# A change to a kernel

A Trainium2 kernel in Tile. Each change is traced through the code before it is run; then its result is given, and at the end why.

## The inputs

From the reference program:

~~~python
D_MODEL = 2048
BATCH = 1
SEQ = 256
DEPTH = 1
PLE_DIM = 256
D_MIX = D_MODEL
MLSTM_HEADS = 4
MLSTM_HEAD_DIM = (D_MIX // 2) // MLSTM_HEADS
MLSTM_WIDTH = MLSTM_HEADS * MLSTM_HEAD_DIM
MLSTM_CHUNK = 64
FOX_HEADS = 8
FOX_HEAD_DIM = (D_MIX - MLSTM_WIDTH) // FOX_HEADS
FOX_WIDTH = FOX_HEADS * FOX_HEAD_DIM
FOX_BLOCK = 128
D_FF = ((8 * D_MODEL // 3 + 255) // 256) * 256
CONV_WIDTH = 3
EPS = 1e-6
IN_SIZES = (MLSTM_WIDTH, MLSTM_WIDTH, MLSTM_WIDTH, MLSTM_WIDTH, MLSTM_HEADS, MLSTM_HEADS,
            FOX_WIDTH, FOX_WIDTH, FOX_WIDTH, FOX_HEADS)
IN_TOTAL = sum(IN_SIZES)
kernel_name = "hymba_style_mlstm_fox_convffn_ple"
_drawn_inputs = setup_inputs
def setup_inputs(seed: int = 0) -> dict:
    key = jax.random.key(seed)
    ks = jax.random.split(key, 20)
    nrm = jax.random.normal
    f32 = jnp.float32
    x = nrm(ks[0], (BATCH, SEQ, D_MODEL), f32)
    p = nrm(ks[1], (DEPTH, BATCH, SEQ, PLE_DIM), f32)
    mix_norm_g = 1.0 + 0.02 * nrm(ks[2], (DEPTH, D_MODEL), f32)
    w_in = nrm(ks[3], (DEPTH, D_MODEL, IN_TOTAL), f32) * D_MODEL ** -0.5
    m_i_bias = 0.1 * nrm(ks[4], (DEPTH, MLSTM_HEADS), f32)
    m_f_bias = jnp.linspace(3.0, 6.0, MLSTM_HEADS, dtype=f32)[None, :] + 0.01 * nrm(ks[5], (DEPTH, MLSTM_HEADS), f32)
    mlstm_gate_bias = jnp.concatenate([m_i_bias, m_f_bias], axis=-1)
    mlstm_out_g = 1.0 + 0.02 * nrm(ks[6], (DEPTH, MLSTM_WIDTH), f32)
    fox_q_g = 1.0 + 0.02 * nrm(ks[7], (DEPTH, FOX_HEAD_DIM), f32)
    fox_k_g = 1.0 + 0.02 * nrm(ks[8], (DEPTH, FOX_HEAD_DIM), f32)
    fox_f_bias = jnp.linspace(1.0, 5.0, FOX_HEADS, dtype=f32)[None, :] + 0.01 * nrm(ks[9], (DEPTH, FOX_HEADS), f32)
    w_out = nrm(ks[10], (DEPTH, D_MIX, D_MODEL), f32) * D_MIX ** -0.5
    ffn_norm_g = 1.0 + 0.02 * nrm(ks[11], (DEPTH, D_MODEL), f32)
    w_up = nrm(ks[12], (DEPTH, D_MODEL, 2 * D_FF), f32) * D_MODEL ** -0.5
    conv_w = nrm(ks[13], (DEPTH, CONV_WIDTH, D_FF), f32) * CONV_WIDTH ** -0.5
    conv_b = 0.02 * nrm(ks[14], (DEPTH, D_FF), f32)
    w_down = nrm(ks[15], (DEPTH, D_FF, D_MODEL), f32) * D_FF ** -0.5
    ple_norm_g = 1.0 + 0.02 * nrm(ks[16], (DEPTH, D_MODEL), f32)
    w_ple_gate = nrm(ks[17], (DEPTH, D_MODEL, D_MODEL), f32) * D_MODEL ** -0.5
    w_ple_proj = nrm(ks[18], (DEPTH, PLE_DIM, D_MODEL), f32) * PLE_DIM ** -0.5
    return {"x": x, "p": p, "mix_norm_g": mix_norm_g, "w_in": w_in,
            "mlstm_gate_bias": mlstm_gate_bias, "mlstm_out_g": mlstm_out_g,
            "fox_q_g": fox_q_g, "fox_k_g": fox_k_g, "fox_f_bias": fox_f_bias,
            "w_out": w_out, "ffn_norm_g": ffn_norm_g, "w_up": w_up, "conv_w": conv_w,
            "conv_b": conv_b, "w_down": w_down, "ple_norm_g": ple_norm_g,
            "w_ple_gate": w_ple_gate, "w_ple_proj": w_ple_proj}
def setup_inputs(seed=0):
    import zlib
    import numpy as np
    out = dict(_drawn_inputs(seed))
    spreads = {}
    factors = {'mlstm_out_g': 7.57,
     'fox_q_g': 8.0,
     'fox_k_g': 8.0,
     'ffn_norm_g': 4.192,
     'conv_b': 5.95,
     'ple_norm_g': 8.0}
    for name, (base, spread) in spreads.items():
        noise = np.random.default_rng([zlib.crc32(name.encode()), seed]).standard_normal(out[name].shape)
        drawn = base * np.exp(spread * noise) if base else spread * noise
        out[name] = __import__('jax').numpy.asarray(drawn.astype(out[name].dtype))
    for name, factor in factors.items():
        out[name] = (out[name] * factor).astype(out[name].dtype)
    return out
~~~

## The kernel

This version passes the check below. Parts that the changes do not touch are left out, as marked.

~~~python
from collections import deque
from contextlib import ExitStack
import concourse.bass as bass
import concourse.tile as tile
from concourse import mybir
from concourse._compat import with_exitstack
from concourse.masks import make_identity
F32 = mybir.dt.float32
F32R = mybir.dt.float32r
AF = mybir.ActivationFunctionType
ALU = mybir.AluOpType
AX = mybir.AxisListType
P = 128
S = 256
NT = S // P
D = 2048
KD = D // P
PLE = 256
MH, MD = 4, 256
FH, FD = 8, 128
FF = 5632
KF = FF // P
EPS = 1e-6
BIG = 1e30
C_MQ, C_MK, C_MV, C_MO, C_MI = 0, 1024, 2048, 3072, 4096
FOX_GROUPS = (512, 512, 416, 416, 408, 416, 408)
GATED = 1032
BLK = 1024
RAW, PARTS = 4, 4
AHEAD_SPLIT = 3
RAW_FFN = 2
PARTS_FFN = 1
QF = 24
SEVEN = ((3, 5, 7), (13, 15, 17))
ONCE = (7,)
S_UP = (0,)
S_OUT = (4, 5)
UP_ORDER = (4, (5,))
PAD = 112
# ... lines 40 to 46 left out
):
    nc = tc.nc
    act, dve, pe, pool = nc.scalar, nc.vector, nc.tensor, nc.gpsimd
    cp = ctx.enter_context(tc.tile_pool(name="const", bufs=1))
    sm = ctx.enter_context(tc.tile_pool(name="small", bufs=1))
    bp = ctx.enter_context(tc.tile_pool(name="big", bufs=1))
    wp = ctx.enter_context(tc.tile_pool(name="w", bufs=3))
    ps = ctx.enter_context(tc.tile_pool(name="ps", bufs=4, space=bass.MemoryType.PSUM))
    def bank(tag, name):
        return ps.tile([P, 512], F32, tag=tag, name=name)
    def f32(ap):
        return ap.bitcast(F32)
    act.preload_act_table_set("natural_log_exp_and_others")
    g1 = cp.tile([16, P], F32, name="g1")
    act.dma_start(out=g1, in_=mix_norm_g[0].rearrange("(k c) -> k c", c=P))
    pool.memset(bp.tile([P, PAD], F32, name="pad")[:, 0:1], 0.0)
    xs = bp.tile([P, NT, D], F32, name="xs")
    xv = x[0].rearrange("(t p) d -> p t d", p=P)
    ones = cp.tile([P, P], F32, name="ones")
# ... lines 66 to 69 left out
    ident = cp.tile([P, P], F32, name="ident")
    make_identity(nc, ident)
    neghalf = cp.tile([P, NT * FH], F32, name="neghalf")
    pool.memset(neghalf, -0.5)
    vrows = cp.tile([42, P], F32, name="vrows")
# ... lines 75 to 78 left out
    gbias = cp.tile([P, 16], F32, name="gbias")
    pool.dma_start(out=gbias[:, 0:8], in_=mlstm_gate_bias[0][None, :].broadcast_to([P, 8]))
    pool.dma_start(out=gbias[:, 8:16], in_=fox_f_bias[0][None, :].broadcast_to([P, 8]))
    vT = cp.tile([P, 42], F32, name="vT")
    g_fqk = cp.tile([P, 1], F32, name="g_fqk")
    g_mix = cp.tile([P, 16], F32, name="g_mix")
    g_ffn, g_ple, g_ml = vT[:, 0:16], vT[:, 16:32], vT[:, 32:40]
    g_fq, g_fk = vT[:, 40:41], vT[:, 41:42]
    def gains(dst, rows, n):
        bk = bank("aux", "gT")
        pe.transpose(bk[:, :n], rows, ident[:n, :n])
        dve.tensor_copy(dst, bk[:, :n])
    gains(g_mix, g1, 16)
    cT = cp.tile([P, 4 * KF], F32, name="cT")
    def load_conv(mp):
        def gen():
            cs = mp.tile([P, 512], F32, tag="qk", name="cs", bufs=2)
            act.dma_start(out=cs[0:88, 0:128], in_=conv_w[0, 0:2].rearrange("w (k c) -> (w k) c", c=P))
            act.dma_start(out=cs[0:44, 128:256], in_=conv_w[0, 2].rearrange("(k c) -> k c", c=P))
            act.dma_start(out=cs[44:88, 128:256], in_=conv_b[0].rearrange("(k c) -> k c", c=P))
            yield 3
            bk = bank("aux", "cTp")
            for i in range(2):
                pe.transpose(bk[:, i * 88 : (i + 1) * 88], cs[0:88, i * P : (i + 1) * P], ident[:88, :88])
            dve.tensor_copy(cT, bk[:, :176])
            yield
        side.append(gen())
    def split_T(dst, src, scale=None):
        hi, lo = dst[..., 0:256], dst[..., 256:512]
        if scale is None:
            act.copy(hi, src)
            dve.tensor_sub(lo, src, f32(hi))
        else:
            act.activation(hi, src, AF.Copy, scale=scale)
            dve.scalar_tensor_tensor(out=lo, in0=src, scalar=scale, in1=f32(hi),
                                     op0=ALU.mult, op1=ALU.subtract)
    def transpose_x(dst, k0, g):
        for k in (k0, k0 + 1):
            bk = bank("aux", f"xT{k}")
            for t in range(NT):
                pe.transpose(bk[:, t * P : (t + 1) * P], xs[:, t, k * P : (k + 1) * P], ident)
            split_T(dst[:, k, :], bk[:, 0:256], scale=g[:, k : k + 1])
    def sumsq(ssq, c, n):
        for t in range(NT):
            junk = sm.tile([P, 512], F32, tag="junk", name="junk")[:, :n]
            act.activation(junk, xs[:, t, c * n : (c + 1) * n], AF.Square, accum_out=ssq[:, t, c : c + 1])
    def rsqrt_mean(dst, src, n):
        w = src.shape[1]
        v = sm.tile([P, 16], F32, tag="rs_v", name="rs_v", bufs=2)
        dve.tensor_scalar(v[:, :w], src, 1.0 / n, EPS, op0=ALU.mult, op1=ALU.add)
        pool.tensor_tensor(out=dst, in0=v[:, :w], in1=neghalf[:, :w], op=ALU.pow)
    def rstd_of(ssq, name):
        tot = sm.tile([P, NT], F32, name=f"tot_{name}")
        dve.tensor_reduce(out=tot, in_=ssq, axis=AX.X, op=ALU.add)
        r = sm.tile([P, NT], F32, name=f"rstd_{name}")
        rsqrt_mean(r, tot, D)
        return r
    last = {}
    def traced():
        return nc.cur_bb.bb.instructions[-1]
    side = deque()
    turn, clock, asleep = [0], [0], {}
    def pull(n):
        clock[0] += 1
        flush = n > 10 ** 3
        while n > 0 and side:
            awake = [job for job in side if flush or asleep.get(id(job), 0) <= clock[0]]
            if not awake:
                return
# ... lines 148 to 158 left out
        def __init__(self, fn, srcs=(), split=None, frees=(), prep=None, load=None):
            self.fn, self.srcs, self.split, self.frees = fn, srcs, split, frees
            self.prep, self.load, self.raws = prep, load, []
    more_parts = {}
    def halves(raw, w):
        extra = more_parts.get("pool")
        n = more_parts["n"] = more_parts.get("n", -1) + 1
        src = wp if extra is None or n % (PARTS + PARTS_FFN) < PARTS else extra
        bufs = PARTS if src is wp else PARTS_FFN
        hi = src.tile([P, BLK], F32R, tag="hi", name="hi", bufs=bufs)
        lo = src.tile([P, BLK], F32R, tag="lo", name="lo", bufs=bufs)
        act.copy(hi[:, :w], raw[:, :w])
        last["hi"] = traced()
        dve.tensor_sub(lo[:, :w], raw[:, :w], f32(hi[:, :w]))
        return hi, lo
    def run_stream(steps, pulls, more, ramp=False, more_halves=False):
# ... lines 175 to 185 left out
        def load():
            nonlocal nl
            while nl < len(loads) and (nl < ring or freed[nl - ring]):
                st, i = loads[nl]
                if i == 0 and st.load is not None:
                    st.load()
                src = st.srcs[i]
                kb, n = src.shape[1], src.shape[2]
                if nl % ring < RAW:
                    raw = wp.tile([P, BLK], F32, tag="raw", name=f"raw{nl}", bufs=RAW)
                else:
                    raw = more.tile([P, BLK], F32, tag="raw", name=f"raw{nl}", bufs=RAW_FFN)
# ... lines 198 to 216 left out
    def wsrc(w, k0, kb, c0, n):
        return w[0, k0 * P : (k0 + kb) * P, c0 : c0 + n].rearrange("(k p) n -> p k n", p=P)
    def token_group(w, korder, actT, c0, n, finish, tag="mm", prep=None, load=None, halved=False):
# ... lines 220 to 225 left out
        for bi, (k0, kb) in enumerate(starts):
            def fn(hi, lo, bi=bi, k0=k0):
# ... lines 228 to 231 left out
                final = bi == len(starts) - 1
                if halved and bi == len(starts) - 2:
                    st["kept"] = [(k0, hi, lo)]
                    return
                for t, c, e, bk in st["b"]:
                    for k, h, l in (st.get("kept", []) if final else []) + [(k0, hi, lo)]:
                        for i in range(h.shape[1]):
                            a = actT()
                            a = a(k + i) if callable(a) else a[:, k + i, :]
                            ah, al = a[:, t * P : (t + 1) * P], a[:, 256 + t * P : 256 + (t + 1) * P]
                            first = bi == 0 and i == 0
                            last = final and k == k0 and i == h.shape[1] - 1
                            pe.matmul(bk[:, : e - c], ah, h[:, i, c:e], start=first, stop=False)
                            pe.matmul(bk[:, : e - c], ah, l[:, i, c:e], start=False, stop=False)
# ... lines 246 to 248 left out
            def split(raws, kb=kb):
                return [v[:, : kb * n].rearrange("p (k n) -> p k n", k=kb) for v in halves(raws[0], kb * n)]
            pair = k0 % 2 == 0
            st_ = Step(fn, [wsrc(w, k0, kb, c0, n)], split, prep=pair and prep and (lambda k0=k0: prep(k0)) or None,
                       load=pair and load and (lambda k0=k0: load(k0)) or None)
            st_.frees = [(st_, 0)]
            blocks.append(st_)
        return blocks
    def quad_group(src, seq, unit, tags, mid, end):
        st, steps, todo = {}, [], []
        opened = {}
        def add(ops, srcs=(), split=None, frees=(), after=None):
            step = Step(None, srcs, split, frees)
            n0 = len(todo)
            todo.extend(ops)
            def fn(hi, lo):
                for n in range(n0, len(todo)):
                    if n >= n0 + len(ops):
                        break
                    bk, key, h = todo[n]
                    if bk not in st:
                        st[bk] = bank(tags[bk[0] == "Q"], f"qg{bk}")
                    ah, al = unit(*key)
                    cols = slice(h * 512, (h + 1) * 512)
                    first = all(t[0] != bk for t in todo[:n])
                    final = all(t[0] != bk for t in todo[n + 1 :])
                    pe.matmul(st[bk], ah, hi[:, cols], start=first, stop=False)
                    pe.matmul(st[bk], ah, lo[:, cols], start=False, stop=False)
                    pe.matmul(st[bk], al, hi[:, cols], start=False, stop=final)
                    if final and bk[0] == "D":
                        end(int(bk[1]) - 1, int(bk[2]) - 1, st[bk])
                if after is not None:
                    after()
            step.fn = fn
            steps.append(step)
            return step
        nclose = [sum(kind == "c2" for kind, _ in seq)]
        def closed():
            nclose[0] -= 1
            if nclose[0] == 0:
                mid(st)
        for kind, p in seq:
            if kind == "R":
                p, i = divmod(p, 2)
                ops = [(f"D{t + 1}{n + 1}", (p, f"{t + 1}{i + 1}"), n) for n in range(2) for t in range(NT)]
                step = add(ops, [src(2 * p + i)], lambda raws: halves(raws[0], BLK))
                step.frees = [(step, 0)]
            elif kind == "o1":
                opened[p] = step = add([("D12", (p, "E3"), 1), ("D11", (p, "12"), 0)], [src(2 * p), src(2 * p + 1)],
                                       lambda raws: halves(raws[1], BLK))
            elif kind == "o2":
                def split(_, step=opened[p]):
                    r0, r1 = step.raws
                    hl = halves(r0, 512)
                    for dst, oth in ((r0[:, 0:512], r0[:, 512:1024]), (r0[:, 512:1024], r1[:, 512:1024]),
                                     (r1[:, 512:1024], r0[:, 0:512]), (r1[:, 0:512], r1[:, 512:1024])):
                        dve.tensor_add(dst, dst, oth)
                    return hl
                add([("Q1", (p, "11"), 0)], split=split)
            elif kind == "c1":
                add([("Q5", (p, "E5"), 0), ("Q7", (p, "E7"), 1)],
                    split=lambda _, step=opened[p]: halves(step.raws[0], BLK), frees=[(opened[p], 0)])
            else:
                add([("Q6", (p, "E6"), 1), ("D21", (p, "22"), 0)],
                    split=lambda _, step=opened[p]: halves(step.raws[1], BLK), frees=[(opened[p], 1)], after=closed)
        return steps
    def spare(i, name):
        n = (1024, 1024, 2048)[i]
        return bp.tile([P, n], F32, tag=f"spare{i}", name=name)
    def temps(i, name="t"):
        v = spare(i, name)
        return v[:, 0:512], v[:, 512:1024]
    turns = [0]
    def tags():
        turns[0] ^= 1
        return ("aux", "mm") if turns[0] else ("mm", "aux")
    def seven_sums(x, a, e):
        a = a.rearrange("p (k s) -> p k s", k=2)
        e = e.rearrange("p (e s) -> p e s", e=4)
        dve.tensor_add(a, f32(x[:, :, 0:256]), f32(x[:, :, 256:512]))
        a11, a12, a21, a22 = a[:, 0, 0:128], a[:, 1, 0:128], a[:, 0, 128:256], a[:, 1, 128:256]
        for dst, p0, p1 in ((e[:, 1], a21, a22), (e[:, 3], a21, a11), (e[:, 2], a11, e[:, 1]),
                            (e[:, 0], a12, e[:, 2])):
            dve.tensor_sub(dst, p0, p1)
        return e
    def weave(rs, ss, head, between):
        r = deque(("R", 2 * p + i) for p in rs for i in range(2))
        seq = [r.popleft() for _ in range(head)]
        for p, n in zip(ss, between):
            for kind, m in (("o1", n // 3), ("o2", n - n // 3 - 1), ("c1", 0), ("c2", 1)):
                seq.append((kind, p))
                seq.extend(r.popleft() for _ in range(m))
        return seq + list(r)
    def sum_mid(c):
        def f(st):
            xc = [[xs[:, t, (c + n) * 512 : (c + n + 1) * 512] for n in range(2)] for t in range(NT)]
            a, b = temps(0)
            act.copy(a, st["Q1"])
            dve.tensor_add(xc[0][0], st["Q1"], xc[0][0])
            dve.tensor_sub(b, st["Q6"], a)
            dve.tensor_add(a, st["Q5"], b)
            dve.tensor_add(b, st["Q7"], b)
            dve.tensor_add(xc[0][1], xc[0][1], a)
            dve.tensor_add(a, st["Q7"], a)
            dve.tensor_sub(xc[1][0], xc[1][0], b)
            dve.tensor_add(xc[1][1], xc[1][1], a)
        return f
    dp = ctx.enter_context(tc.tile_pool(name="rows", bufs=1, space=bass.MemoryType.DRAM))
    apool = ctx.enter_context(tc.tile_pool(name="acts", bufs=1))
    aT = {}
    def new_aT(name):
        aT["cur"] = apool.tile([P, KD, 512], F32R, tag="aT", name=name)
        return aT["cur"]
    all_k = list(range(0, KD, 2))
    with tc.tile_pool(name="mix", bufs=1) as mp:
        early = mp.tile([P, 5, 768], F32, tag="cat0", name="early")
        turnL = mp.tile([P, 2, 768], F32, tag="cat1", name="turnL")
        cats = {}
        def cat(k):
            n = k // 8
            if n not in cats:
                cats[n] = mp.tile([P, 8, 512], F32R, tag=f"cat{n}", name=f"cat{n}")
            return cats[n][:, k % 8]
        tri = mp.tile([P, P], F32, name="tri")
# ... lines 373 to 375 left out
        mk_q = mp.tile([P, 3 * P], F32, name="mk_q")
        mk_k = mp.tile([P, 3 * P], F32, name="mk_k")
# ... lines 378 to 384 left out
        ssq1 = sm.tile([P, NT, 8], F32, name="ssq1")
        r1 = {}
        def load_x(k0):
            cols = slice(k0 * P, (k0 + 2) * P)
            nc.sync.dma_start(out=xs[:, :, cols], in_=xv[:, :, cols])
        def rows():
            yield 2
            gains(vT, vrows, 42)
            dve.tensor_mul(g_fqk, g_fq, g_fk)
        def prep_x(k0):
            transpose_x(hT, k0, g_mix)
            if k0 >= 4:
                with tc.issue_after(last["hi"]):
                    sumsq(ssq1, k0 // 2 - 2, 256)
            if k0 == KD - 2:
                sumsq(ssq1, 6, 256)
                sumsq(ssq1, 7, 256)
                r1["t"] = rstd_of(ssq1, "mix")
                side.append(rows())
        def zbuf():
            return mp.tile([P, NT * GATED], F32, tag="zb", name="zb", bufs=3)
        z = {}
        gates = sm.tile([P, NT, 16], F32, name="gates")
        def evac(dst, c0, n, func=AF.Copy):
            def f(t, b):
                act.activation(dst()[:, t, c0 : c0 + n], b[:, :n], func, scale=r1["t"][:, t : t + 1])
            return f
        def get(name):
            def f():
                if name not in z:
                    z[name] = zbuf()[:, 0:2048].rearrange("p (t c) -> p t c", t=NT)
                return z[name]
            return f
        def after(f, *jobs):
            def h(t, b):
                f(t, b)
                if t == NT - 1:
                    for j in jobs:
                        j()
            return h
        def zhalves(name):
            return z[name][:, 0:2048].rearrange("p (c t d) -> p c t d", c=2, t=NT)
        def fox_part(c0, c1):
            for name, a0, n in (("mi", 0, 8), ("fq", 8, 512), ("fq", 520, 512), ("fk", 1032, 512), ("fk", 1544, 512),
# ... lines 429 to 432 left out
                if name == "mi":
                    dst = lambda t: gates[:, t, 0:8]
                elif name == "ff":
                    dst = lambda t: gates[:, t, 8:16]
                else:
                    def dst(t, name=name, i=i - a0, j=j - a0, c=(a0 - 8) // 512 % 2):
                        if name not in z:
                            z[name] = zbuf()
                        if name == "fv":
                            return z[name][:, t * 1024 + i : t * 1024 + j]
                        return zhalves(name)[:, c, t, i:j]
                yield i - c0, j - c0, dst
        def fox_evac(c0, c1):
            parts = list(fox_part(c0, c1))
            def f(t, b):
                for i, j, dst in parts:
                    act.activation(dst(t), b[:, i:j], AF.Copy, scale=r1["t"][:, t : t + 1])
            return f
        ready = set()
        def fox_norm(name):
            def gen():
                zz = zhalves(name)
                moved = []
                ss = sm.tile([P, 2, NT, 4], F32, name=f"ss_{name}")
                for c in range(2):
                    for t in range(NT):
                        for f in range(4):
                            junk = sm.tile([P, 512], F32, tag="junk", name="junk")[:, :FD]
# ... lines 461 to 463 left out
                r = sm.tile([P, NT * FH], F32, name=f"r_{name}")
                rsqrt_mean(r, ss.rearrange("p c t f -> p (c t f)"), FD)
                yield
                for c in range(2):
# ... lines 468 to 470 left out
                    if c == 0:
                        T = mp.tile([P, 1536], F32, tag="wt", name="fsq")[:, :1024]
                    else:
                        T = spare(0, "fsq1")
                    T = T.rearrange("p (j g r) -> p j g r", j=4, g=8)
# ... lines 476 to 481 left out
                    yield from squares(flat, T)
                    if name == "fq" and c == 1:
                        for n, (Y, w) in enumerate(moved):
                            yield 3 * n
# ... lines 486 to 489 left out
        def squares(flat, T):
            for i in range(4):
                for j in range(4):
                    nc.sync.dma_start(out=flat[32 * j : 32 * j + 32, 256 * i : 256 * i + 256],
                                      in_=T[32 * i : 32 * i + 32, j].rearrange("p g r -> p (g r)"))
                    yield
        g, sent = {}, {}
        def gate_math():
            def gen():
# ... lines 499 to 501 left out
                t = [sm.tile([P, NT, 12], F32, name=f"gt{i}") for i in range(5)]
# ... lines 503 to 512 left out
                lf = sm.tile([P, NT, 12], F32, name="lf")
# ... lines 514 to 519 left out
                Fs = sm.tile([P, NT, 12], F32, name="Fs")
                dve.tensor_copy(Fs, bk[:, 0:24].rearrange("p (t c) -> p t c", t=NT))
                yield
                aF = sm.tile([P, NT, 12], F32, name="aF")
# ... lines 524 to 528 left out
                aFT = mp.tile([12, S], F32, name="aFT")
                dve.tensor_copy(aFT, bk[:12, :S])
                rows = dp.tile([16, 384], F32, name="rows")
# ... lines 532 to 534 left out
                M = mp.tile([4, S], F32, name="M")
# ... lines 536 to 542 left out
                m = sm.tile([P, NT, 4], F32, name="m")
                dve.tensor_add(m, Fs[:, :, 0:4], bk[:, 0:8].rearrange("p (t c) -> p t c", t=NT))
                em = sm.tile([P, NT, 4], F32, name="em")
# ... lines 546 to 549 left out
        def row_bcast(h, flat):
            v = flat.rearrange("p (e c) -> p e c", e=2)
            nc.sync.dma_start(out=flat,
                              in_=g["rows"].rearrange("h c -> (h c)")[None, h * 384 : (h + 2) * 384].broadcast_to([P, 768]))
            return v
        def fox_heads():
            bias, fetched = {}, {}
            def fetch(h0):
                bias[h0] = row_bcast(8 + h0, early[:, h0 // 2])
                fetched[h0] = clock[0]
            def first():
                while "em" not in g:
                    yield 1
                for h0 in (0, 2, 4, 6):
                    fetch(h0)
                    yield
            side.append(first())
            def gen(pairs):
                while "em" not in g or len(ready) < 2:
                    yield 1
                T = turnL[:, pairs[0] // 2].rearrange("p (j g r) -> p j g r", j=4, g=6)
# ... lines 571 to 574 left out
                for h0 in pairs:
                    while h0 not in bias or clock[0] < fetched[h0] + 3:
                        yield 1
                    L = bias[h0]
# ... lines 579 to 585 left out
                    mn = sm.tile([P, 2, NT], F32, tag="mn", name="mn", bufs=2)
# ... lines 587 to 598 left out
                    rs = sm.tile([P, 2, NT], F32, tag="rs", name="rs", bufs=2)
# ... lines 600 to 603 left out
                    rr = sm.tile([P, 2, NT], F32, tag="rr", name="rr", bufs=2)
# ... lines 605 to 621 left out
                for h0 in pairs:
                    if clock[0] < sent[h0] + 3:
                        yield sent[h0] + 3 - clock[0]
                    W = bias[h0].rearrange("p e c -> p (e c)").rearrange("p (i e c r) -> p e c i r", i=4, e=2, c=3)
# ... lines 626 to 639 left out
        def qk_evac(name, grp, done=None):
            def f(t, b):
                key = name, grp
                if t == 0:
                    if key == ("mq", 1):
                        qkT["second"] = spare(2, "qkT1")
                    m = int(name == "mk")
                    T = qkT["second"][:, m * 1024 : m * 1024 + 1024] if grp else spare(m, f"{name}T0")
                    qkT[key] = T.rearrange("p (f t r) -> p f t r", f=4, t=NT)
                    qkT["sq", key] = mp.tile([P, 1536], F32, tag="wt", name="sq")[:, :1024].rearrange(
                        "p (j f t r) -> p j f t r", j=4, f=4, t=NT)
                T = qkT["sq", key]
                zz = mp.tile([P, 512], F32, tag="qk", name="zz", bufs=2)
                act.activation(zz, b, AF.Copy, scale=r1["t"][:, t : t + 1])
                dve.transpose(T[:, :, :, t].rearrange("p j f r -> p f j r"), zz.rearrange("p (f j c) -> p f j c", f=4, j=4))
                if t == NT - 1:
                    side.appendleft(spread(qkT[key], T, done, name == "mq"))
            return f
        def spread(dst, T, done, runs):
            for i in range(4):
                for j in range(4):
                    rows, src = slice(32 * j, 32 * j + 32), T[32 * i : 32 * i + 32, j]
                    if runs:
                        nc.sync.dma_start(out=dst[rows].rearrange("p f t r -> p (f t r)")[:, 256 * i : 256 * i + 256],
                                          in_=src.rearrange("p f t r -> p (f t r)"))
                    else:
                        nc.sync.dma_start(out=dst[rows, :, :, 32 * i : 32 * i + 32], in_=src)
                    if j % 2 == 1:
                        yield
            if done is not None:
                done()
        WT = {}
        def mlstm_scores():
            def gen():
                while "em" not in g:
                    yield 1
                wt = mp.tile([P, 1536], F32, tag="wt", name="wt")
                for h in range(MH):
                    if h % 2 == 0:
                        Ds = row_bcast(h, early[:, 4])
                        yield 3
                    Dp = Ds[:, h % 2]
                    aF = g["aF"]
                    dve.scalar_tensor_tensor(out=Dp[:, 0:256], in0=Dp[:, 0:256], scalar=aF[:, 0, h : h + 1],
                                             in1=mk_k[:, 0:256], op0=ALU.subtract, op1=ALU.add)
                    dve.scalar_tensor_tensor(out=Dp[:, 256:384], in0=Dp[:, 256:384], scalar=aF[:, 1, h : h + 1],
                                             in1=mk_k[:, 256:384], op0=ALU.subtract, op1=ALU.add)
                    act.activation(Dp, Dp, AF.Exp, scale=-1.0)
                    yield
                    sb = bank("aux", "msc")
                    mq, mk = qkT["mq", h // 2], qkT["mk", h // 2]
                    mq = mq.rearrange("p f t r -> p (f t r)").rearrange("p (i f t r) -> p f t i r", i=4, f=4, t=NT)
                    for i in range(2):
                        f = 2 * (h % 2) + i
                        pe.matmul(sb[:, 0:256], mk[:, f, 0], mq[:, f], start=i == 0, stop=i == 1)
                    for i in range(2):
                        f = 2 * (h % 2) + i
                        pe.matmul(sb[:, 256:384], mk[:, f, 1], mq[:, f, 1], start=i == 0, stop=i == 1)
                    W = wt[:, h * 384 : (h + 1) * 384]
                    dve.scalar_tensor_tensor(out=W, in0=sb[:, 0:384], scalar=MD ** -0.5, in1=Dp,
                                             op0=ALU.mult, op1=ALU.mult)
                    WT[h] = W
                    yield
            side.append(gen())
        ha = {}
        def mlstm_out():
            def gen():
                zv = z["mv"]
                for h in range(MH):
                    while h not in WT:
                        yield 1
                    W = WT[h]
                    obs = []
                    for t in range(NT):
                        ob = bank("aux", "mob")
                        for s in range(t + 1):
                            lhs = W[:, (0, 128, 256)[t + s] : (0, 128, 256)[t + s] + 128]
                            pe.matmul(ob[:, 0:257], lhs, zv[:, s, h * 258 : h * 258 + 257],
                                      start=s == 0, stop=s == t)
                        obs.append(ob)
                    yield
                    dn = sm.tile([P, NT], F32, tag="dn", name="dn", bufs=2)
                    hq = sm.tile([P, NT], F32, tag="hq", name="hq", bufs=2)
                    for t in range(NT):
                        dve.tensor_copy(dn[:, t : t + 1], obs[t][:, 256:257])
                    dve.scalar_tensor_tensor(out=dn, in0=dn, scalar=-1.0, in1=dn, op0=ALU.mult, op1=ALU.max)
                    dve.tensor_max(dn, dn, g["em"][:, :, h])
                    dve.reciprocal(dn, dn)
                    for t in range(NT):
                        hs = zv[:, t, h * 258 : h * 258 + MD]
                        act.activation(hs, obs[t][:, 0:256], AF.Copy, scale=dn[:, t : t + 1])
                        junk = sm.tile([P, 512], F32, tag="junk", name="junk")[:, :MD]
                        act.activation(junk, hs, AF.Square, accum_out=hq[:, t : t + 1])
                    rh = sm.tile([P, NT], F32, tag="rh", name=f"rh{h}", bufs=4)
                    rsqrt_mean(rh, hq, MD)
                    ha[h] = rh
                    yield
            side.append(gen())
        def mlstm_gate(heads):
            def gen():
                zo, zv = z["mo"], z["mv"]
                while heads[1] not in ha or len(WT) < MH or len(sent) < 5:
                    yield 1
                h4, T, Y = spare(2, "hag")[:, 0:1024], spare(0, "hsq"), spare(1, "hsy")
                for n, h in enumerate(heads):
                    for t in range(NT):
                        dve.scalar_tensor_tensor(out=h4[:, 512 * n + 256 * t : 512 * n + 256 * t + MD],
                                                 in0=zv[:, t, h * 258 : h * 258 + MD], scalar=ha[h][:, t : t + 1],
                                                 in1=zo[:, t, h * MD : (h + 1) * MD], op0=ALU.mult, op1=ALU.mult)
                    yield
                T4 = T.rearrange("p (j g r) -> p j g r", j=4, g=8)
                dve.transpose(T4.rearrange("p j g r -> p g j r"), h4.rearrange("p (g j r) -> p g j r", g=8, j=4))
                yield
                for i in range(4):
                    for j in range(4):
                        nc.sync.dma_start(out=Y[32 * j : 32 * j + 32, 256 * i : 256 * i + 256],
                                          in_=T4[32 * i : 32 * i + 32, j].rearrange("p g r -> p (g r)"))
                    yield 1
                yield 3
                V = Y.rearrange("p (b h t i r) -> p h i t b r", b=4, h=2, t=NT, i=2)
                for n, h in enumerate(heads):
                    for i in range(2):
                        hi, lo = (cat(2 * h + i)[:, e * 256 : (e + 1) * 256].rearrange("p (t b r) -> p t b r", t=NT, b=4)
                                  for e in range(2))
                        gain = g_ml[:, 2 * h + i : 2 * h + i + 1]
                        act.activation(hi, V[:, n, i], AF.Copy, scale=gain)
                        for t in range(NT):
                            dve.scalar_tensor_tensor(out=lo[:, t], in0=V[:, n, i, t], scalar=gain, in1=f32(hi[:, t]),
                                                     op0=ALU.mult, op1=ALU.subtract)
                    yield
            side.append(gen())
        def mv_evac(grp):
            def f(t, b):
                if "mv" not in z:
                    z["mv"] = zbuf().rearrange("p (t c) -> p t c", t=NT)
                    ov = z["mv"].rearrange("p t (h c) -> p t h c", h=MH)[:, :, :, 256:257]
                    pool.memset(ov, 1.0)
                dst = z["mv"][:, t, grp * 516 : (grp + 1) * 516].rearrange("p (h c) -> p h c", h=2)
                act.activation(dst[:, :, 0:256], b.rearrange("p (h c) -> p h c", h=2), AF.Copy,
                               scale=r1["t"][:, t : t + 1])
            return f
        blocks = []
        def add(c0, n, finish, **kw):
            blocks.extend(token_group(w_in, all_k, lambda: hT, c0, n, finish, **kw))
        c0 = 0
        for i, n in enumerate(FOX_GROUPS):
            jobs = {2: [lambda: fox_norm("fq")], 4: [lambda: fox_norm("fk")], 6: [gate_math, fox_heads]}.get(i, [])
            kw = dict(prep=prep_x, load=load_x) if i == 0 else {}
            add(C_MI + c0, n, after(fox_evac(c0, c0 + n), *jobs), **kw)
            c0 += n
        for c in range(2):
            add(C_MQ + c * 512, 512, qk_evac("mq", c))
        for c in range(2):
            add(C_MK + c * 512, 512, qk_evac("mk", c, mlstm_scores if c == 1 else None))
        for c in range(2):
            f = mv_evac(c)
            add(C_MV + c * 512, 512, after(f, mlstm_out) if c == 1 else f)
        for c in range(2):
            f = evac(get("mo"), c * 512, 512, AF.Sigmoid)
            jobs = [lambda c=c: mlstm_gate((2 * c, 2 * c + 1))] + ([lambda: load_conv(mp), lambda: side.append(cat_sums())] if c == 0 else [])
            add(C_MO + c * 512, 512, after(f, *jobs))
        ssq2 = sm.tile([P, NT, 4], F32, name="ssq2")
        def resid(c, ssq, dst, gain, room, nt):
            st = {}
            def f(t, b):
                xc = xs[:, t, c * 512 : (c + 1) * 512]
                dve.tensor_add(xc, b, xc)
                if t == 0:
                    st["T"], st["Y"] = room()
                dve.transpose(st["T"][:, :, 4 * t : 4 * t + 4].rearrange("p j f r -> p f j r"),
                              xc.rearrange("p (f j r) -> p f j r", f=4, j=4))
                if t == NT - 1:
                    (side if c < nt else late).append(turned(c, st["T"], st["Y"], dst, gain, dst is not get_x2T))
                    sumsq(ssq, c, 512)
            return f
        late = []
        def turned(c, T, Y, dst, gain, ffn):
            if c == 3 or c == 1 and not ffn:
                yield 4
            for n in range(16):
                i, j = divmod(n, 4)
                nc.sync.dma_start(out=Y[32 * j : 32 * j + 32, :, 32 * i : 32 * i + 32], in_=T[32 * i : 32 * i + 32, j])
                if ffn and c < 2:
                    yield
                elif j == 3:
                    yield 1
            yield 3
            for f in range(4):
                k = 4 * c + f
                hi, lo = (dst()[:, k, e * 256 : (e + 1) * 256].rearrange("p (t q) -> p t q", t=NT) for e in range(2))
                src = Y.rearrange("p (t f) q -> p t f q", t=NT)[:, :, f]
                act.activation(hi, src, AF.Copy, scale=gain[:, k : k + 1])
                dve.scalar_tensor_tensor(out=lo, in0=src, scalar=gain[:, k : k + 1], in1=f32(hi),
                                         op0=ALU.mult, op1=ALU.subtract)
                if f % 2 == 1:
                    yield
        def zb_room():
            v = mp.tile([P, NT * GATED], F32, tag="zb", name="turn", bufs=3)
            return (v[:, 0:1024].rearrange("p (j g r) -> p j g r", j=4, g=8),
                    v[:, 1024:2048].rearrange("p (g q) -> p g q", g=8))
        def spare_room(c):
            T, Y = (spare(0, "turn"), spare(1, "turn")) if c == 3 else (lambda v: (v[:, 0:1024], v[:, 1024:2048]))(spare(2, "turn"))
            return T.rearrange("p (j g r) -> p j g r", j=4, g=8), Y.rearrange("p (g q) -> p g q", g=8)
        x2T = {}
        def get_x2T():
            if "t" not in x2T:
                x2T["t"] = new_aT("x2T")
            return x2T["t"]
        catE = {}
        def cat_sums():
            while "done" not in sent or len(ha) < MH:
                yield 1
            t = catE["t"] = mp.tile([P, 6, 256], F32R, tag="wt", name="catE")
            for n, p in enumerate(S_OUT):
                k = 2 * p - 8
                e = seven_sums(cats[1][:, k : k + 2], *(mp.tile([P, 512], F32, tag="qk", name="ce", bufs=2) for _ in range(2)))
                yield
                w = t[:, 3 * n : 3 * n + 3].rearrange("p u (e s) -> p u e s", e=2)
                v3 = cats[1][:, k].rearrange("p (e s) -> p e s", e=2)[:, :, -128:]
                act.copy(w[:, :, 0], e[:, 1:4])
                act.copy(v3[:, 0], e[:, 0])
                dve.tensor_sub(w[:, :, 1], e[:, 1:4], f32(w[:, :, 0]))
                dve.tensor_sub(v3[:, 1], e[:, 0], f32(v3[:, 0]))
                yield
            catE["done"] = True
        def cat_unit(p, name):
            if name in ("E5", "E6", "E7"):
                v = catE["t"][:, 3 * S_OUT.index(p) + "567".index(name[1])]
                return v[:, 0:128], v[:, 128:256]
            t, i = (1, 0) if name == "E3" else (int(name[0]) - 1, int(name[1]) - 1)
            v = cat(2 * p + i)
            return v[:, t * P : (t + 1) * P], v[:, 256 + t * P : 256 + (t + 1) * P]
        def out_end(c):
            done = [resid(c + n, ssq2, get_x2T, g_ffn, zb_room if c == 0 else lambda n=n: spare_room(2 + n), 2)
                    for n in range(2)]
            return lambda t, n, b: done[n](t, b)
        for c in (0, 2):
            seq = weave((6,7,0,1,2,3), S_OUT, 6, (2, 3))
            cols = w_out[0][:, c * 512 : (c + 2) * 512].rearrange("k (h n) -> k h n", h=2)
            grp = quad_group(lambda k, cols=cols: cols[k * P : (k + 1) * P], seq, cat_unit, tags(), sum_mid(c), out_end(c))
            if c == 0:
                st = grp[seq.index(("R", 4))]
                st.fn = lambda hi, lo, fn=st.fn: (pull(10 ** 6), fn(hi, lo))
            blocks.extend(grp)
        run_stream(blocks, 2, mp, ramp=True)
        pull(10 ** 6)
    with tc.tile_pool(name="ffn", bufs=1) as fp:
        uT = fp.tile([P, QF, 512], F32R, name="uT")
        uE = fp.tile([P, 10, 256], F32R, name="uE")
        in_seven = {p: i for ps_ in SEVEN for i, p in enumerate(ps_)}
        rstd2 = rstd_of(ssq2, "ffn")
        halo = [fp.tile([P, 4, NT, 4, 2], F32, name=f"halo{i}") for i in range(2)]
        for h in halo:
            pool.memset(h, 0.0)
        sq = {}
        def sq_tile(name):
            return spare(2, name).rearrange("p (a j t f r) -> p a j t f r", a=2, j=4, t=NT, f=4)
        x2 = aT["cur"]
        x2E = fp.tile([P, len(S_UP), 4, 256], F32R, name="x2E")
        def x2_sums():
            yield from late[1]
            for i, p in enumerate(S_UP):
                e = seven_sums(x2[:, 2 * p : 2 * p + 2, :], *temps(0))
                yield
                h = x2E[:, i].rearrange("p u (e s) -> p u e s", e=2)
                act.copy(h[:, :, 0], e)
                dve.tensor_sub(h[:, :, 1], e, f32(h[:, :, 0]))
                yield
        def x2_unit(p, name):
            if name[0] == "E":
                v = x2E[:, S_UP.index(p), "3567".index(name[1])]
                return v[:, 0:128], v[:, 128:256]
            t, k = int(name[0]) - 1, 2 * p + int(name[1]) - 1
            return x2[:, k, t * P : (t + 1) * P], x2[:, k, 256 + t * P : 256 + (t + 1) * P]
        nr = sm.tile([P, NT], F32, name="nr")
        dve.tensor_scalar_mul(nr, rstd2, -1.0)
        comb = {}
        def up_mid(q):
            def f(st):
                (t11, t12), (t21, t22) = temps(0), temps(1)
                act.copy(t22, st["Q1"])
                act.activation(t11, st["Q1"], AF.Copy, scale=rstd2[:, 0:1])
                dve.tensor_sub(t21, st["Q6"], t22)
                dve.tensor_add(t12, st["Q5"], t21)
                dve.tensor_add(t21, st["Q7"], t21)
                dve.tensor_add(t22, st["Q7"], t12)
                for v, r in ((t12, rstd2[:, 0:1]), (t21, nr[:, 1:2]), (t22, rstd2[:, 1:2])):
                    act.activation(v, v, AF.Copy, scale=r)
                comb[q] = (t11, t12), (t21, t22)
            return f
        def up_end(q):
            def f(t, ag, b):
                if t == 0 and ag == 0:
                    sq[q] = sq_tile("sq")
                z = comb[q][t][ag]
                dve.scalar_tensor_tensor(out=z, in0=b, scalar=rstd2[:, t : t + 1], in1=z, op0=ALU.mult, op1=ALU.add)
                dve.transpose(sq[q][:, ag, :, t].rearrange("p j f r -> p f j r"),
                              z.rearrange("p (f j c) -> p f j c", f=4, j=4))
                if ag == 1 and t == NT - 1:
                    side.append(ffn_job(q))
            return f
        def up_evac(q, ag):
            def f(t, b):
                if ag == 0 and t == 0:
                    sq[q] = sq_tile("sq")
                if t == 0:
                    comb[q, ag] = temps(ag)
                z = comb[q, ag][t]
                act.activation(z, b, AF.Copy, scale=rstd2[:, t : t + 1])
                dve.transpose(sq[q][:, ag, :, t].rearrange("p j f r -> p f j r"),
                              z.rearrange("p (f j c) -> p f j c", f=4, j=4))
                if ag == 1 and t == NT - 1:
                    side.append(ffn_job(q))
            return f
        def ffn_job(q):
            T = sq.pop(q)
            Y = fp.tile([P, 2, 4, NT, 4, 32], F32, tag="Y", name="Y")
            for i in range(4):
                for j in range(4):
                    nc.sync.dma_start(out=Y[32 * j : 32 * j + 32, :, i], in_=T[32 * i : 32 * i + 32, :, j])
                    if j % 2 == 1:
                        yield
            yield 2
            a, g = Y[:, 0], Y[:, 1]
            taps = [cT[:, 44 * w + 4 * q : 44 * w + 4 * q + 4] for w in range(4)]
            c = T[:, 1].rearrange("p j t f r -> p (j t f r)").rearrange("p (i t f r) -> p i t f r", i=4, t=NT, f=4)
            H = halo[q % 2]
            E = fp.tile([P, 4, NT, 4, 2], F32, tag="E", name="E", bufs=2)
            e1 = fp.tile([P, 8, 4], F32, tag="e1", name="e1", bufs=2)
            Hm, Em = (v.rearrange("p i t f e -> p (i t) f e") for v in (H, E))
            pool.tensor_copy(H[:, 1:4].rearrange("p i t f e -> p (i t f) e"),
                             a[:, 0:3, :, :, 30:32].rearrange("p i t f e -> p (i t f) e"))
            pool.tensor_copy(H[:, 0, 1], a[:, 3, 0, :, 30:32])
            pool.tensor_tensor(out=Em, in0=Hm, in1=taps[0].unsqueeze(1).unsqueeze(3).broadcast_to([P, 8, 4, 2]),
                               op=ALU.mult)
            pool.tensor_tensor(out=e1, in0=Hm[..., 1], in1=taps[1].unsqueeze(1).broadcast_to([P, 8, 4]), op=ALU.mult)
            pool.tensor_tensor(out=Em[..., 0], in0=Em[..., 0], in1=e1, op=ALU.add)
            am, cm = (v.rearrange("p i t f r -> p (i t) f r") for v in (a, c))
            for f in range(4):
                act.activation(cm[:, :, f], am[:, :, f], AF.Identity, scale=taps[2][:, f : f + 1],
                               bias=taps[3][:, f : f + 1])
                for d in (1, 2):
                    dve.scalar_tensor_tensor(out=cm[:, :, f, d:32], in0=am[:, :, f, 0 : 32 - d],
                                             scalar=taps[2 - d][:, f : f + 1], in1=cm[:, :, f, d:32],
                                             op0=ALU.mult, op1=ALU.add)
                if f % 2 == 1:
                    yield
            edge = c[..., 0:2].rearrange("p i t f e -> p (i t f) e")
            dve.tensor_add(edge, edge, E.rearrange("p i t f e -> p (i t f) e"))
            cf = c.rearrange("p i t f r -> p (i t f r)")
            act.activation(cf, cf, AF.Gelu)
            yield
            u = a.rearrange("p i t f r -> p (i t f r)").rearrange("p (f t i r) -> p f t i r", f=4, t=NT, i=4)
            for f in range(4):
                pool.tensor_tensor(out=u[:, f], in0=c[:, :, :, f].rearrange("p i t r -> p t i r"),
                                   in1=g[:, :, :, f].rearrange("p i t r -> p t i r"), op=ALU.mult)
            yield
            k = 4 * q % QF
            split_T(uT[:, k : k + 4, :], u.rearrange("p f t i r -> p f (t i r)"))
            yield
            for p in (2 * q, 2 * q + 1):
                if p in in_seven:
                    f = 2 * (p % 2)
                    v = u[:, f : f + 2].rearrange("p f t i r -> p f t (i r)")
                    e = cf[:, 0:512].rearrange("p (e s) -> p e s", e=4)
                    a11, a12, a21, a22 = v[:, 0, 0], v[:, 1, 0], v[:, 0, 1], v[:, 1, 1]
                    for dst, p0, p1 in ((e[:, 1], a21, a22), (e[:, 3], a21, a11), (e[:, 2], a11, e[:, 1]),
                                        (e[:, 0], a12, e[:, 2])):
                        dve.tensor_sub(dst, p0, p1)
                    yield
                    n = 3 * in_seven[p]
                    w = uE[:, n : n + 3].rearrange("p u (e s) -> p u e s", e=2)
                    v3 = uE[:, 9] if p in ONCE else uT[:, 2 * p % QF]
                    v3 = v3.rearrange("p (e s) -> p e s", e=2)[:, :, -128:]
                    act.copy(w[:, :, 0], e[:, 1:4])
                    act.copy(v3[:, 0], e[:, 0])
                    dve.tensor_sub(w[:, :, 1], e[:, 1:4], f32(w[:, :, 0]))
                    dve.tensor_sub(v3[:, 1], e[:, 0], f32(v3[:, 0]))
                    yield
        def sq_rooms():
            st = {}
            def room(n):
                if "T" not in st:
                    st["T"] = sq_tile("turnT")
                    st["Y"] = fp.tile([P, 2, 4, NT, 4, 32], F32, tag="Y", name="turnY")
                return (st["T"][:, n].rearrange("p j t f r -> p j (t f) r"),
                        st["Y"][:, n].rearrange("p i t f r -> p (i t f r)").rearrange("p (g q) -> p g q", g=8))
            return room
        ssq3 = sm.tile([P, NT, 4], F32, name="ssq3")
        x3T = {}
        def get_x3T():
            if "t" not in x3T:
                x3T["t"] = new_aT("x3T")
            return x3T["t"]
        blocks = []
        def up(q):
            if q == 0:
                g0, g1 = (token_group(w_up, all_k, lambda: x2, ag * FF, 512, up_evac(q, ag), tag=("aux", "mm")[ag])
                          for ag in range(2))
                blocks.extend(g0[:4] + g1[:4] + g0[4:6] + g1[4:6] + g0[6:] + g1[6:])
                return
            cols = w_up[0].rearrange("k (h n) -> k h n", h=2)[:, :, q * 512 : (q + 1) * 512]
            seq = weave([p for p in range(KD // 2) if p not in S_UP], S_UP, *UP_ORDER)
            blocks.extend(quad_group(lambda k: cols[k * P : (k + 1) * P], seq, x2_unit, tags(), up_mid(q), up_end(q)))
        def u_unit(p, name):
            if name in ("E5", "E6", "E7") or name == "E3" and p in ONCE:
                v = uE[:, 9 if name == "E3" else 3 * in_seven[p] + "567".index(name[1])]
                return v[:, 0:128], v[:, 128:256]
            t, i = (1, 0) if name == "E3" else (int(name[0]) - 1, int(name[1]) - 1)
            v = uT[:, (2 * p + i) % QF]
            return v[:, t * P : (t + 1) * P], v[:, 256 + t * P : 256 + (t + 1) * P]
        pT = {}
        def load_p():
# ... lines 1053 to 1055 left out
            T = T.rearrange("p (j g r) -> p j g r", j=4, g=4)
# ... lines 1057 to 1066 left out
            Y = pr.rearrange("p (i t k r) -> p k t i r", i=4, t=NT, k=2)
# ... lines 1068 to 1072 left out
        def down_end(c, ends):
            room = sq_rooms()
            done = [resid(c + n, ssq3, get_x3T, g_ple, lambda n=n: room(n), 4) for n in range(2)] if ends else None
            def f(t, n, b):
                if ends:
                    done[n](t, b)
                else:
                    xc = xs[:, t, (c + n) * 512 : (c + n + 1) * 512]
                    dve.tensor_add(xc, b, xc)
            return f
        def down(pairs, seven, ends, order):
            for c in (0, 2):
                now = seven[: len(order[c // 2][1])]
                seq = weave([p for p in pairs if p not in now], now, *order[c // 2])
                first = [i for i, (kind, p) in enumerate(seq) if kind == "R" and p // 4 == pairs[-1] // 2][0]
                cols = w_down[0][:, c * 512 : (c + 2) * 512].rearrange("k (h n) -> k h n", h=2)
                grp = quad_group(lambda k, cols=cols: cols[k * P : (k + 1) * P], seq, u_unit, tags(), sum_mid(c),
                                 down_end(c, ends))
                if c == 0:
# ... lines 1092 to 1105 left out
        def proj_done(c0, t, b):
            pj[c0, t] = b
# ... lines 1108 to 1133 left out
_INS = ['x', 'p', 'mix_norm_g', 'w_in', 'mlstm_gate_bias', 'mlstm_out_g', 'fox_q_g', 'fox_k_g',
        'fox_f_bias', 'w_out', 'ffn_norm_g', 'w_up', 'conv_w', 'conv_b', 'w_down', 'ple_norm_g',
        'w_ple_gate', 'w_ple_proj']
_OUTS = [((1, 256, 2048), 'float32')]
def kernel(**inputs):
# ... lines 1139 to 1145 left out
    for name in _INS:
        a = _np.ascontiguousarray(inputs[name])
        arrays[f"in_{name}_dram"] = a
        args.append(nc.dram_tensor(f"in_{name}_dram", a.shape, _mybir.dt.from_np(a.dtype), kind="ExternalInput").ap())
    for i, (shape, dtype) in enumerate(_OUTS):
        dt = _mybir.dt.from_np(_np.dtype(dtype))
        args.append(nc.dram_tensor(f"out_{i}_dram", shape, dt, kind="ExternalOutput").ap())
# ... lines 1153 to 1158 left out
~~~

## The check

Each version is built for the chip and then run in the instruction-level simulator with its race detector on. The run must end, and the outputs must be finite and agree with the reference within bounds. A version can fail by a data race, a semaphore race, a deadlock, NaN or inf, wrong values, a read of memory that it has not written, or a refusal by the build. The simulator fills memory that was never written with NaN and refuses most reads of bytes that still belong to an earlier tile. Tile gives a tile its slot at its first write; tiles of one tag take their slots in the order in which the code first writes them, while other ready work may be reordered; a deadlock over slots is found when the kernel is built.

## Change 1, to the kernel above

~~~diff
--- before.py
+++ after.py
@@ -815,15 +815,15 @@
         late = []
         def turned(c, T, Y, dst, gain, ffn):
             if c == 3 or c == 1 and not ffn:
-                yield 4
+                yield 4 if c == 3 else 8
             for n in range(16):
                 i, j = divmod(n, 4)
                 nc.sync.dma_start(out=Y[32 * j : 32 * j + 32, :, 32 * i : 32 * i + 32], in_=T[32 * i : 32 * i + 32, j])
                 if ffn and c < 2:
                     yield
-                elif j == 3:
+                elif j == 3 or j == 1 and c < 2:
                     yield 1
-            yield 3
+            yield 4
             for f in range(4):
                 k = 4 * c + f
                 hi, lo = (dst()[:, k, e * 256 : (e + 1) * 256].rearrange("p (t q) -> p t q", t=NT) for e in range(2))
@@ -874,7 +874,7 @@
                     for n in range(2)]
             return lambda t, n, b: done[n](t, b)
         for c in (0, 2):
-            seq = weave((6,7,0,1,2,3), S_OUT, 6, (2, 3))
+            seq = weave((6,7,0,1,2,3), S_OUT, 6, (3, 3))
             cols = w_out[0][:, c * 512 : (c + 2) * 512].rearrange("k (h n) -> k h n", h=2)
             grp = quad_group(lambda k, cols=cols: cols[k * P : (k + 1) * P], seq, cat_unit, tags(), sum_mid(c), out_end(c))
             if c == 0:
~~~

### Trace

1. Hunks in order.
 - `yield 4 if c == 3 else 8`: the initial sleep of `turned` for c = 1 after w_out grows from 4 to 8. Job timing only.
 - `elif j == 3 or j == 1 and c < 2`: more pauses among the 16 transposing DMAs from T to Y. `ffn` with c < 2 takes the earlier branch, so only w_out's c = 0, 1 change.
 - `yield 3` to `yield 4`: a longer pause before Y is read and `x2T` or `x3T` is written, for every c.
 - `weave(..., 6, (3, 3))`: the step order of both w_out groups. It touches `raw`, `hi`/`lo`, the D and Q banks and the reads of `cat`.

2. `weave` by hand. The deque is R12, R13, R14, R15, R0, R1, R2 to R7. Head 6 leaves R2 to R7. For n = 3: o1 is followed by 3//3 = 1, o2 by 3-1-1 = 1, c1 by 0, c2 by 1.
 - New: six heads, o1(4), R2, o2(4), R3, c1, c2, R4, o1(5), R5, o2, R6, c1, c2, R7.
 - Old: six heads, o1(4), o2(4), R2, c1, c2, R3, o1(5), R4, o2, R5, c1, c2, R6, R7.
 Six are popped from six, so the deque never underflows. Both have 20 steps.

3. Does every bank still start and stop once? `first` and `final` come from `todo`, rebuilt in the new order. D12 and D11 start on R12; all four D banks end on R7 at index 19. Q1 is opened by o2(4) and closed by o2(5); Q5 and Q7 by c1; Q6 by c2. `closed` reaches zero at index 18, so `mid` updates xs before R7's `end` adds the D banks.

4. Do held raws jam the ring? Loads: heads 0 to 5, o1(4) 6 and 7, R2 8, R3 9, R4 10, o1(5) 11 and 12, R5 13, R6 14, R7 15. Even with a ring of 4, load 10 needs load 6 freed, which c1(4) does, and c1(4) itself needs no new load. R7's load 15 needs 11, freed by c1(5). Pair 5 already had this shape. The loop of `run_stream` is partly unseen, but no cyclic need arises.

5. Are cat tiles read before they are written? R2 moves from index 8 to 7, R3 from 11 to 9. They read cat(2) and cat(3), head 1 of `mlstm_gate((0, 1))`. R0 and R1 at 4 and 5 already need head 0, written just one generator trip earlier, and the job starts a whole group of eight steps before w_out. R4 reads cat(4), head 2; its flush is found by `seq.index(("R", 4))`, now 12, and precedes R4. o1(4) still sits at 6 for E3; c1(4) moves later; o1(5) now follows the flush. Margin for R2 depends on the partly hidden `pull`.

6. Does the slower `turned` for c = 0, 1 outlive its tiles? T and Y are `zb` tiles of pool mix. The closing `pull(10 ** 6)` inside the with-block empties `side`, waking sleepers, so DMAs and reads are traced first. All 16 DMAs still precede the Y reads in trace order; semaphores come from dependencies, not from yields.

7. The late jobs, c = 2, 3: does the added trip let up(0) read `x2T` early? The block order puts k = 8 at index 8 and k = 12 at index 12. Suppose one pull call after each step and both jobs queued at the start. c = 2 sends its DMAs on calls 1 to 4, sleeps at 5, and formerly wrote at 8, now 9. c = 3 wakes at 5, sends to 8, sleeps at 9, formerly wrote at 12, now 13. Under that model index 8 would read unwritten x2T. The model is not established: the place where the late jobs are queued, the position of the pull relative to `fn`, and any flush lie in lines 148 to 158, 198 to 216 and 1092 to 1105. This stays an open risk.

8. For x3T, c = 0, 1 in `side` and later ones in `late` get one trip more; the consumers are hidden likewise. T and Y there are the `sq_rooms` tiles, whose tags keep the same first-write order among the printed jobs.

9. No shape, dtype, space or operand changes. The printed code closes the weave, banks, ring and w_out flush. The riskiest access is up(0)'s read of x2T k = 8 to 15 after the longer sleep; no printed line proves it late, and none proves it safe. R2's cat(2) read is second. The forecast leans to a pass, with a read of unwritten memory as the failure if the hidden margin is zero.

Verdict before the run: it passes the check (chance of passing: 66 in 100).

### Result

The version read memory that it had not written, or went out of bounds.

~~~text
RuntimeError: Attempt to read data for sbuf tensor x2T_3844 (id: 645) accessed memory that's potentially conflicting with
  - hT_140 (line 360, id: 23)
~~~

## Trying a fix

Step 7 names this fault: the added trip lets up(0) read unwritten `x2T`, id 645, where `hT_140`, id 23, still owns the shared `aT` slot. The late writes need their pause of 3 back; the `x3T` jobs, with no printed margin, get it too. The w_out jobs that the flush covers keep 4.

~~~diff
--- before.py
+++ after.py
@@ -824,5 +824,5 @@
                 elif j == 3 or j == 1 and c < 2:
                     yield 1
-            yield 4
+            yield 4 if c < 2 and not ffn else 3
             for f in range(4):
                 k = 4 * c + f
~~~

The late jobs of w_out and all `x3T` jobs get their earlier trip counts back, so their writes should again precede the reads in trace order. For c = 0 and 1 after w_out, `pull(10 ** 6)` still finishes every write before the FFN. No tile or space changes. The remaining risk is a turn order inside the left-out part of `pull` that the new weave shifts, or a later fault so far hidden; both look small. Chance of passing: 87 in 100.

The patched version passed the check.

The run bears out that the longer pause of the late `x2T` jobs was the fault. It does not show which k was read early, nor that the `x3T` jobs needed 3; no run tested that part alone. The patched version was not run on a chip. The patch cures by tracing the writes before the reads, and gives up the added trip there. The try's words that `hT_140` still owns the slot hold only for bytes that `x2T` had not yet written: the flushed writes of c = 0 and 1 had already given `x2T` the slot. Where the first late job is queued and how `pull` picks jobs are in left-out lines, so the restored margin rests on the passing run and not on printed code.

## Why change 1 failed

The rule comes from the code plus the message. Yields only space out the tracing, and Tile orders accesses as traced, so a matmul traced before its operand's writer gets no wait for it. Before the change the pause of 3 kept these writers ahead, with no flush behind them: `pull(10 ** 6)` drains `side`, not `late`. On a chip the matmuls would likely multiply stale `hT` data and give wrong values, by the code's trace order (not run).

The trace in hindsight. Step 7 went wrong in its weighing. It reached the fault and left it: "Under that model index 8 would read unwritten x2T", then step 9 wrote "none proves it safe", and the forecast leaned to a pass. Its own counts gave 8 against index 8 and 12 against index 12 before the change, then 9 and 13 after. Under that model the old delays fitted these readers with no trip to spare, so the added trip was the natural suspect. The assumption was that unseen slack existed.

Step 8 is false where it puts later jobs in `late`. `down_end` calls `resid(..., 4)`, so `c < nt` holds for every c, and all four go to `side`.

Step 6, which speaks of c = 0 and 1, holds. The earlier `cat` reads that step 5 left open stand unchanged in the patched version, and so do the longer pauses of c = 0 and 1 after w_out.

To carry over. When a change lengthens or adds a yield in a generator that writes a tile, count the pull calls to its first write against the index of the step that first reads it, separately for jobs that no flush drains before that read. If the added trips exceed the slack of the old count, forecast the fault; where the old count fits exactly, one trip is enough.
